# A change to a kernel

A Trainium2 kernel in Tile. Each change is traced through the code before it is run; then its result is given, and at the end why.

## The inputs

From the reference program:

~~~python
D_MODEL = 1024
BATCH = 1
SEQ = 256
DEPTH = 2
BLOCK_Q = 128
EPS = 1e-6
NEG = -1e30
D_FF = 2816
MLA_HEADS = 8
MLA_Q_RANK = 256
MLA_KV_RANK = 128
MLA_NOPE = 64
MLA_ROPE = 32
MLA_V = 64
ROPE_THETA = 10000.0
SWA_HEADS = 8
SWA_KV_HEADS = 2
SWA_HD = 64
SWA_WINDOW = 128
NSA_HEADS = 8
NSA_KV_HEADS = 2
NSA_HD = 64
NSA_CMP_LEN = 32
NSA_CMP_STRIDE = 16
NSA_CMP_HIDDEN = 128
NSA_SEL_LEN = 64
NSA_TOPK = 16
NSA_WINDOW = 512
NSA_FORCE = 1e4
DIFF_HEADS = 4
DIFF_HD = 64
N_BUCKETS = 32
MAX_DIST = 128
N_BIAS_HEADS = SWA_HEADS + NSA_HEADS + DIFF_HEADS
N_BRANCH = 4
BRANCH_W = 512
IN_COLS = sum(COL_SIZES)
N_MIXERS = 2
N_ATTN_LAYERS = (DEPTH + 1) // 2
N_RET_LAYERS = DEPTH // 2
NORM_EPS = 1e-6
N_NORMS = 6
DILATED_GROUPS = ((128, 1), (512, 4), (2048, 16))
N_GROUPS = len(DILATED_GROUPS)
H_A = 16
DH_A = 64
D_A = H_A * DH_A
ATTN_IN_COLS = N_GROUPS * 3 * D_A
BLK = 64
NEG_INF = -1e30
NUM_BUCKETS = 32
REL_MAX_DISTANCE = 1024
H_R = 4
DK_R = D_MODEL // H_R
D_V = H_R * DV_R
def setup_inputs(seed=0):
    out = dict(first_inputs(seed))
    for name, value in second_inputs(seed + 1).items():
        if name != "x":
            out[name + "_2"] = value
    return out
def setup_inputs(seed=0):
    import zlib
    import numpy as np
    out = dict(_drawn_inputs(seed))
    spreads = {}
    factors = {'mla_q_norm': 5.474, 'swa_sinks': 3.882}
    for name, (base, spread) in spreads.items():
        noise = np.random.default_rng([zlib.crc32(name.encode()), seed]).standard_normal(out[name].shape)
        drawn = base * np.exp(spread * noise) if base else spread * noise
        out[name] = jnp.asarray(drawn.astype(out[name].dtype))
    for name, factor in factors.items():
        out[name] = (out[name] * factor).astype(out[name].dtype)
    return out
~~~

## The kernel

This version passes the check below. Parts that the changes do not touch are left out, as marked.

~~~python
import math
from collections import deque
from contextlib import ExitStack
from itertools import islice
import numpy as np
import concourse.bass as bass
import concourse.bacc as bacc
import concourse.tile as tile
from concourse import mybir
from concourse.bass_utils import run_bass_kernel_spmd
FT = mybir.dt.float32
FR = mybir.dt.float32r
BF = mybir.dt.bfloat16
AF = mybir.ActivationFunctionType
OP = mybir.AluOpType
AX = mybir.AxisListType
S, D, DFF = 256, 1024, 2816
P = 128
KC = D // P
KF = DFF // P
# ... lines 21 to 61 left out
    for c0, rel, ok in ((0, off, np.abs(off) <= 64), (512, 2 * d, (d % 2 == 0) & (np.abs(d) < 128)),
                        (768, 2 * d, (d % 8 == 0) & (np.abs(d) < 128))):
# ... lines 64 to 83 left out
class Weave:
    def __init__(self):
        self.main, self.aux = deque(), deque()
    def add(self, *gens):
        self.main.extend(gens)
# ... lines 89 to 95 left out
    def fill(self, ns=math.inf):
        self.step(self.aux)
        while ns > 0 and (n := self.step(self.main)) is not None:
# ... lines 99 to 101 left out
            self.step(self.main)
    def drain(self):
        self.fill()
        while self.step(self.aux) is not None:
            pass
# ... lines 107 to 112 stand in the diff
        self.const = pool("const", bufs=1)
        self.ring = pool("ring", bufs=3)
        self.act = pool("act", bufs=1)
        self.nrm = pool("nrm", bufs=2)
        self.psum = pool("psum", bufs=8, space=bass.MemoryType.PSUM)
        self.dram = pool("dram", bufs=1, space=bass.MemoryType.DRAM)
        nc = self.nc
        self.ident = self.const.tile([P, P], FT, name="ident")
        nc.sync.dma_start(self.ident, a["c_ident"])
        self.mhalf = self.const.tile([P, 8], FT, name="mhalf")
        nc.gpsimd.memset(self.mhalf, -0.5)
        self.h = [self.act.tile([P, D], FT, name=f"h{t}") for t in range(2)]
# ... lines 125 to 129 left out
    def bank(self, tag):
        return self.psum.tile([P, 512], FT, tag=tag, name="bank", bufs={"a": 3, "s": 3, "o": 2}[tag])
    def unit(self, parts, n, fix=None, moves=None, place=None):
        nc = self.nc
        w = self.ring.tile([P, 2048], FT, tag="w", name="w")
        hi, lo = (place(x) if place else self.ring.tile([P, 2048], FR, tag=x, name=x) for x in ("hi", "lo"))
        for dst, src in parts(w):
# ... lines 137 to 142 left out
        for dst, src in moves:
            nc.scalar.activation(dst(hi), src(w), AF.Copy)
            nc.vector.tensor_sub(dst(lo), src(w), dst(hi).bitcast(FT))
        return hi, lo
    def unit_kc(self, src, k, c, place=None, cuts=1):
        n = k // cuts
        hi, lo = self.unit(lambda w: [(w[:, i * c:(i + n) * c].rearrange("p (k c) -> p k c", k=n), src[:, i:i + n])
                                      for i in range(0, k, n)], k * c, place=place)
        v = lambda t: t[:, :k * c].rearrange("p (k c) -> p k c", k=k)
        return v(hi), v(lo)
    def mm3(self, out, s, m, start, stop):
        (sh, sl), (mh, ml) = s, m
        self.mm(out, sh, mh, start, False)
        self.mm(out, sh, ml, False, False)
        self.mm(out, sl, mh, False, stop)
    def mm(self, out, s, m, start=True, stop=True):
        i = self.nc.tensor.matmul(out, s, m, start=start, stop=stop)
        name = out.tensor.name
        if start and name in self.last:
            self.tc.add_manual_dep(i.ins, self.last[name], NOSYNC)
        self.last[name] = self.newest = i.ins.name
    def split(self, dst, sl, src):
        hi, lo = dst
# ... lines 166 to 172 stand in the diff
        nc = self.nc
        r = self.nrm.tile([P, 1], FT, tag=tag, name="rstd", bufs=4)
        nc.vector.scalar_tensor_tensor(r, ss[:, 0:1], EPS, ss[:, 1:2], op0=OP.add, op1=OP.add)
        nc.gpsimd.tensor_tensor(r, r, self.mhalf[:, 0:1], op=OP.pow)
        return r
    def pow_rstd(self, x):
        self.nc.vector.tensor_scalar(x, x, EPS, None, op0=OP.add)
        self.nc.gpsimd.tensor_tensor(x, x, self.mhalf[:, :x.shape[1]], op=OP.pow)
    def meansq(self, x, acc, n, scale=1.0):
        junk = self.nrm.tile([P, 512], BF, tag="junk", name="junk", bufs=1)
        self.nc.scalar.activation(junk[:, :x.shape[1]], x, AF.Square, scale=scale / math.sqrt(n), accum_out=acc)
    def ss_tile(self, tag):
        return self.nrm.tile([P, 2], FT, tag=tag, name="ss", bufs=4)
    def half(self, c):
        return slice(512 * c, 512 * c + 512)
    def h_stats(self, t, c):
        if c == 0:
            self.ss[t] = self.ss_tile("ssh")
        self.meansq(self.h[t][:, self.half(c)], self.ss[t][:, c:c + 1], D)
    def xT_tiles(self):
        hi = self.act.tile([P, KC, S], FR, tag="xhi", name="xhi")
        lo = self.act.tile([P, KC, S], FR, tag="xlo", name="xlo")
        return hi, lo
    def norm_T(self, t, g, xT):
        nc = self.nc
        r = self.rstd(self.ss[t])
        U = []
# ... lines 200 to 206 left out
    def to_T(self, u, xT, k0, t, behind=None):
        nc = self.nc
        n = u.shape[1] // P
        ps = self.bank("s")
        for j in range(n):
            i = nc.tensor.transpose(ps[:, P * j:P * j + P], u[:, P * j:P * j + P], self.ident)
            if behind:
                self.tc.add_manual_dep(i.ins, behind, NOSYNC)
        self.split(xT, (slice(None), slice(k0, k0 + n), slice(t * P, t * P + P)),
                   ps[:, :P * n].rearrange("p (k c) -> p k c", k=n))
    def swiglu_p(self, G, U, n):
        nc = self.nc
        th = self.ffn.tile([P, 512], FT, tag="th", name="th")
# ... lines 220 to 224 left out
    def ffn_phase(self, x_gain, wg, wu, wd, finish, ahead, meanwhile=None, first=False):
        tc, nc = self.tc, self.nc
        with tc.tile_pool(name="ffn", bufs=2) as self.ffn:
            place = lambda x: self.ffn.tile([P, 2048], FR, tag="unit" + x, name=x, bufs=2)
            xT, self.xT = self.xT, None
            if xT is None:
                xT = self.xT_tiles()
# ... lines 232 to 235 left out
            pT = (self.ffn.tile([P, KF, S], FR, tag="pThi", name="pThi", bufs=1),
                  self.ffn.tile([P, KF, S], FR, tag="pTlo", name="pTlo", bufs=1))
# ... lines 238 to 272 left out
    def rows_out(self, yT, nk, src, finish, last=4, tags="os", place=None, even=False):
# ... lines 274 to 278 left out
        for k in range(0, nk - last, 2):
            u = self.unit_kc(src(k, 2), 2, D)
# ... lines 281 to 285 left out
        U = [self.unit_kc(src(k, 2), 2, D, place if place and k >= nk - (2 if even else 4) else None) for k in range(nk - last, nk, 2)]
        ks = range(nk - last, nk)
        order = [(0, c, k) for k in ks for c in range(2)] if even else [(0, c, k) for c in range(2) for k in ks]
        order += [(1, c, k) for k in ks[:-2] for c in range(2)] + [(1, c, k) for c in range(2) for k in ks[-2:]]
        for i, (t, c, k) in enumerate(order):
            mul(U[(k - ks[0]) // 2], k % 2, k, t, c)
            if k == nk - 1:
# ... lines 293 to 295 left out
    def add_scaled(self, scale):
        def finish(t, c, acc):
            h = self.h[t][:, self.half(c)]
            self.nc.vector.scalar_tensor_tensor(h, acc, scale, h, op0=OP.mult, op1=OP.add)
            self.h_stats(t, c)
        return finish
    def add_final(self, scale, final_gain, next_gain):
        nc = self.nc
        fg, g = self.gain(final_gain), self.gain(next_gain)
        xT = self.xT = self.xT_tiles()
        V, S2 = {}, {}
        def finish(t, c, acc):
            h = self.h[t][:, self.half(c)]
            nc.vector.scalar_tensor_tensor(h, acc, scale, h, op0=OP.mult, op1=OP.add)
            self.h_stats(t, c)
            v = V[c] = self.ffn.tile([P, 512], FT, tag="th", name="v")
            nc.vector.tensor_mul(v, h, fg[:, self.half(c)])
            if c == 0:
                S2[t] = self.ss_tile("ssf")
            self.meansq(v, S2[t][:, c:c + 1], D)
# ... lines 316 to 318 left out
            r2 = self.nrm.tile([P, 1], FT, tag="rstdf", name="r2", bufs=4)
            nc.vector.tensor_add(s2[:, 0:1], s2[:, 0:1], s2[:, 1:2])
            nc.vector.scalar_tensor_tensor(r2, s2[:, 0:1], r, r, op0=OP.mult, op1=OP.mult)
            self.pow_rstd(r2)
            nc.vector.tensor_mul(r2, r2, r)
            for c in range(2):
                u = self.nrm.tile([P, 512], FT, tag="u", name="u", bufs=2)
                nc.vector.scalar_tensor_tensor(u, V[c], r2, g[:, self.half(c)], op0=OP.mult, op1=OP.mult)
                self.to_T(u, xT, 4 * c, t)
                nc.scalar.activation(self.h[t][:, self.half(c)], V[c], AF.Copy, scale=r)
        return finish
    def add_normed(self, g, scale, weight, store=False):
        st = {}
# ... lines 332 to 380 left out
    def bias1(self):
# ... lines 382 to 392 left out
        self.mm(b[:20, :384], tab, oh)
# ... lines 394 to 402 left out
    def bcast(self, src, n, name, tag=None, pool=None):
        t = (pool or self.mx).tile([P, n], FT, tag=tag or name, name=name)
        self.nc.sync.dma_start(t, bass.AP(tensor=src.tensor, offset=src.offset, ap=[[0, P], [1, n]]))
        return t
    def stats(self):
        return tuple(self.mx.tile([P, 2, 8], FT, tag=x, name=x, bufs=3) for x in ("m", "den"))
    def softmax1(self, q, k, T, st, h, sink=None):
        nc = self.nc
        m, den = st
# ... lines 412 to 418 stand in the diff
            nc.scalar.activation(e[:, c], e[:, c], AF.Exp, bias=m[:, t, h:h + 1], scale=-1.0,
                                 accum_out=den[:, t, h:h + 1])
        return e
    def flip1(self, e):
# ... lines 423 to 442 stand in the diff
        w = y.shape[1] // n
# ... lines 444 to 450 stand in the diff
        rec = self.mx.tile([P, 2, 8], FT, tag="rec", name="rec", bufs=2)
        self.nc.vector.reciprocal(rec, den)
        for t in range(2):
            y = self.y_tile()
            self.scaled_heads(y, O[t], rec[:, t])
            self.to_T(y, yT, 0, t)
    def project(self, w, c, xT, b, j, k0=0, nk=KC, first=True, last=True):
        o = b[:, 256 * j:256 * j + 256]
        for k in range(nk):
            self.mm3(o, (w[0][:, k, c], w[1][:, k, c]), (xT[0][:, k0 + k], xT[1][:, k0 + k]),
                     first and k == 0, last and k == nk - 1)
    def tok_lead(self, units, width, xT, t):
        b = self.bank("a")
        ts = slice(t * P, t * P + P)
        for i, u in enumerate(units):
            for k in range(4):
                self.mm3(b[:, :width], (xT[0][:, 4 * i + k, ts], xT[1][:, 4 * i + k, ts]),
                         (u[0][:, k, :width], u[1][:, k, :width]), i == 0 and k == 0, i == 1 and k == 3)
        return b
    def unit4(self, parts, c, fix=None):
        v = lambda t: t[:, :4 * c].rearrange("p (k c) -> p k c", k=4)
        hi, lo = self.unit(lambda w: parts(v(w)), 4 * c, None if fix is None else lambda w: fix(v(w)))
        return v(hi), v(lo)
    def mix1(self, l):
        tc, nc, a, weave = self.tc, self.nc, self.a, self.weave
        with tc.tile_pool(name="mix", bufs=1) as self.mx:
            mx = self.mx
            win = a["w_in"][l]
            xT = self.xT_tiles()
            g = self.gain(a["norm_g"][l, 1])
            for t in range(2):
                self.norm_T(t, g, xT)
# ... lines 483 to 497 stand in the diff
                    parts = lambda w: [(w.rearrange("p (k g c) -> p k g c", k=8, g=2)[:, :, g],
                                        cols(c0 + 256 * g + 128 * i, c0 + 256 * g + 128 * i + 128)) for g in range(2)]
                    move = lambda j: (lambda x: x.rearrange("p (j k g c) -> p j k g c", j=2, k=8, g=2)[:, j],
                                      lambda x: x.rearrange("p (k g j c) -> p j k g c", j=2, k=8, g=2)[:, j])
                    u = tuple(x.rearrange("p (j k c) -> p j k c", j=2, k=8)
                              for x in self.unit(parts, 2048, None, [move(0), move(1)]))
                    b = self.bank("a")
                    for j in range(2):
                        for k in range(KC):
                            self.mm3(b[:, 256 * j:256 * j + 256], tuple(x[:, j, k] for x in u),
                                     (xT[0][:, k], xT[1][:, k]), k == 0, k == KC - 1)
                        yield 2600
                    nc.scalar.activation(qT[:, 2 * i:2 * i + 2], b.rearrange("p (j c) -> p j c", j=2), AF.Copy,
                                         scale=-0.125)
            def keys(name, srcs):
                n = len(srcs)
                wv = lambda w: w[:, :1024 * n].rearrange("p (k g c) -> p k g c", k=8, g=n)
                u = self.unit(lambda w: [(wv(w)[:, :, i], cols(c, c + 128)) for i, c in enumerate(srcs)], 1024 * n)
                b = self.bank("a")
                for j in range(n):
                    for k in range(KC):
                        self.mm3(b[:, 256 * j:256 * j + 256], tuple(wv(x)[:, k, j] for x in u),
                                 (xT[0][:, k], xT[1][:, k]), k == 0, k == KC - 1)
                    yield 2600
                x = R[name] = mx.tile([P, n, S], FT, tag=name, name=name)
                nc.vector.tensor_copy(x, b[:, :256 * n].rearrange("p (j c) -> p j c", j=n))
            def mla_in():
# ... lines 525 to 527 left out
                U = [self.unit4(lambda w, i=i: [(w[:, :, 0:416], rows(i, 0, 416))], 448, swap) for i in range(2)]
# ... lines 529 to 531 left out
                cT = R["cT"] = tuple(mx.tile([P, 3, S], FR, tag="cT" + s, name="cT" + s) for s in ("hi", "lo"))
                B = []
                for t in range(2):
# ... lines 535 to 537 left out
                    parts = ((0, 256), (256, 128))
# ... lines 539 to 554 left out
                krt = mx.tile([P, 1, S], FT, tag="krt", name="krt")
# ... lines 556 to 560 left out
                x = mx.tile([P, 2, S], FT, tag="rot", name="rot")
# ... lines 562 to 564 left out
            def mla_up():
                cT, kT = R["cT"], R["kT"]
                def uq_parts(w):
                    wv = w.rearrange("p (k h c) -> p k h c", k=2, h=8)
                    src = a["mla_w_uq"][l].rearrange("(k p) (h c) -> p k h c", p=P, h=8)
# ... lines 570 to 607 left out
            def diff_in():
                dqk = R["dqk"] = mx.tile([P, 2, 4, S], FT, tag="q8", name="dqk")
                for i in range(4):
                    u = self.unit_kc(cols(2488 + 256 * i, 2744 + 256 * i), KC, 256)
                    b = self.bank("a")
                    for j in range(2):
                        self.project(u, slice(128 * j, 128 * j + 128), xT, b, j)
                        yield 2600
                    nc.scalar.activation(dqk[:, i // 2, 2 * (i % 2):2 * (i % 2) + 2],
                                         b.rearrange("p (j c) -> p j c", j=2), AF.Copy, scale=-0.125 if i < 2 else 1.0)
            merged = mx.tile([P, KC, S], FT, name="merged")
            TH = {}
            def gate(i, cs=range(0, D, 256)):
                wg = a["w_gate"][l, i]
                for c in cs:
                    u = self.unit_kc(wg[:, c:c + 256].rearrange("(k p) c -> p k c", p=P), KC, 256)
                    b = self.bank("a")
                    for j in range(2):
                        self.project(u, slice(P * j, P * j + P), xT, b, j)
                        yield 2600
                    th = TH[i, c] = mx.tile([P, 512], FT, tag="th", name="th", bufs=4)
# ... lines 629 to 640 stand in the diff
                        self.project(u, slice(c0, c0 + P), yT, b, j, 0, 4)
                    ms = merged[:, c // P:c // P + 2]
                    mf = ms.rearrange("p k c -> p (k c)")
                    if i == first:
                        nc.vector.scalar_tensor_tensor(mf, th, 1.0, b, op0=OP.add, op1=OP.mult)
                    else:
                        nc.vector.scalar_tensor_tensor(th, th, 1.0, b, op0=OP.add, op1=OP.mult)
                        nc.vector.tensor_add(mf, mf, th)
                    if mT is not None:
                        self.split(mT, (slice(None), slice(c // P, c // P + 2)), ms)
                    yield 2600
            first = 1
# ... lines 653 to 663 stand in the diff
            tiles = {}
            def bias(h):
                if h not in tiles:
# ... lines 667 to 695 stand in the diff
            T = self.bias1_tile(20, 1)
            qT, kT, v = R["qT"], R["kT"], R["v"]
            def mla(h):
                hs = slice(64 * h, 64 * h + 64)
                return (lambda: self.softmax1(qT[0:96, h], kT[0:96, h], T[:, 0], st_a, h),
                        self.flip1, lambda e: self.pv1(e, (v[0][:, hs], v[1][:, hs]), O_a, hs))
            self.attend([mla(h) for h in range(8)], 3600)
            weave.drain()
            yT = self.yT_tiles()
# ... lines 705 to 739 stand in the diff
            lp = self.bcast(a["diff_lambda"][l], 256, "lp", "cg").rearrange("p (i d) -> p i d", i=4)
            lam = mx.tile([P, 4], FT, name="lam")
            for i in range(2):
                nc.vector.tensor_tensor_reduce(lp[:, 2 * i], lp[:, 2 * i], lp[:, 2 * i + 1], 1.0, 0.0,
                                               OP.mult, OP.add, accum_out=lam[:, i:i + 1])
            nc.scalar.activation(lam[:, 0:2], lam[:, 0:2], AF.Exp)
            nc.vector.tensor_sub(lam[:, 2:3], lam[:, 0:1], lam[:, 1:2])
            nc.vector.tensor_scalar(lam[:, 2:3], lam[:, 2:3], lam_init, None, op0=OP.add)
# ... lines 748 to 754 stand in the diff
                                       2 * h + i) for i in range(2)]
                    ds = st_d[1][:, :, 2 * h:2 * h + 2]
                    nc.vector.reciprocal(ds, ds)
                    nc.vector.tensor_scalar(ds[:, :, 1], ds[:, :, 1], lam[:, 2:3], None, op0=OP.mult)
                    for t, c in enumerate((slice(0, 128), slice(128, 384))):
                        nc.vector.tensor_scalar(E[1][:, c], E[1][:, c], ds[:, t, 1:2], None, op0=OP.mult)
                        nc.vector.scalar_tensor_tensor(E[0][:, c], E[0][:, c], ds[:, t, 0:1], E[1][:, c],
                                                       op0=OP.mult, op1=OP.subtract)
                    return E[0]
                hs = slice(P * h, P * h + P)
                return weights, self.flip1, lambda e: self.pv1(e, (vd[0][:, hs], vd[1][:, hs]), O_d, hs)
            self.attend([diff(h) for h in range(4)], 7500)
            yT = self.yT_tiles()
            Y = []
            for t in range(2):
                y = self.y_tile()
                Y.append(y)
                x = mx.tile([P, 512], FT, tag="rot", name="x")
                r = mx.tile([P, 4], FT, tag="rd", name="r", bufs=2)
                nc.scalar.activation(x, O_d[t], AF.Square, scale=P ** -0.5)
                nc.vector.tensor_reduce(r, x.rearrange("p (h d) -> p h d", h=4), axis=AX.X, op=OP.add)
                self.pow_rstd(r)
                nc.vector.tensor_scalar(r, r, 1.0 - lam_init, None, op0=OP.mult)
                self.scaled_heads(y, O_d[t], r, 4)
                yv = y.rearrange("p (h d) -> p h d", h=4)
                nc.vector.tensor_tensor(yv, yv, sub[:, None, :].to_broadcast([P, 4, P]), op=OP.mult)
            for t in range(2):
                weave.fill(5000 - 2500 * t)
                self.to_T(Y[t], yT, 0, t, self.newest)
            self.debug("yd", yT)
            weave.drain()
# ... lines 786 to 792 stand in the diff
        nc.sync.dma_start(cm, a["c_cmask"])
        w2 = mx.tile([P, 2, 64], FT, name="w2")
        nc.sync.dma_start(w2, a["nsa_cmp_w2"][l].rearrange("i h d -> h i d"))
        for i in range(2):
# ... lines 797 to 801 left out
            nc.tensor.transpose(b[:, 0:16], ps, self.ident[0:16, 0:16])
            nc.vector.tensor_copy(B[:, :, 30], b[:, 0:16])
            for r in range(2):
                for g in range(2):
                    src = nkv[64 * g:64 * g + 64, i]
                    sv = bass.AP(tensor=src.tensor, offset=src.offset + r, ap=[src.ap[0], [2, 16], [16, 15]])
# ... lines 808 to 821 left out
            nc.vector.tensor_scalar(x[:, :, 0:15], hb[:, 0:30].rearrange("p (g c) -> p g c", g=2), pos, None, op0=OP.add)
            nc.vector.tensor_mul(y, x, x)
            nc.vector.tensor_scalar(y, y, 0.044715, 1.0, op0=OP.mult, op1=OP.add)
            nc.vector.tensor_mul(y, y, x)
            nc.scalar.activation(y, y, AF.Tanh, scale=math.sqrt(2.0 / math.pi))
            nc.vector.scalar_tensor_tensor(y, y, 1.0, x, op0=OP.add, op1=OP.mult)
            nc.vector.tensor_scalar(y, y, 0.5, None, op0=OP.mult)
            H.append(y)
        b = self.bank("s")
        for g in range(2):
            self.mm(b[64 * g:64 * g + 64, 0:16], w2[:, 0], H[0][:, g])
# ... lines 833 to 836 left out
        yield 0
        hr = mx.tile([P, 2, 4, 16], FT, name="hr")
        nc.vector.tensor_copy(hr, H[1][:, :, None, :].to_broadcast([P, 2, 4, 16]))
        b = self.bank("s")
# ... lines 841 to 849 stand in the diff
            for j in range(4):
                c = P * t + 32 * j
                self.mm(SC[:, c:c + 32], nq[:, j, t * P:t * P + P], kc.rearrange("p g c -> p (g c)"))
        yield 0
        s = mx.tile([P, 2, 8, 16], FT, name="s")
        mask = lambda i: cm[:, i, :, None, :].to_broadcast([P, 2, 8, 16])
        mn = mx.tile([P, 2, 8], FT, name="mn")
        col = lambda x: x[:, :, :, None].to_broadcast([P, 2, 8, 16])
        for g in range(2):
            nc.vector.tensor_tensor(s[:, :, 4 * g:4 * g + 4],
                                    SC[:, :256].rearrange("p (t j g c) -> p g t j c", t=2, j=4, g=2)[:, g],
                                    mask(1)[:, :, 0:4], op=OP.add)
        nc.vector.tensor_reduce(mn, s, axis=AX.X, op=OP.min)
        nc.vector.tensor_tensor(s, s, col(mn), op=OP.subtract)
        nc.scalar.activation(s, s, AF.Exp, scale=-1.0)
        nc.vector.tensor_tensor(s, s, mask(0), op=OP.mult)
        nc.vector.tensor_reduce(mn, s, axis=AX.X, op=OP.add)
        nc.vector.tensor_scalar(mn, mn, 1.0, None, op0=OP.max)
        nc.vector.reciprocal(mn, mn)
        nc.vector.tensor_mul(mn, mn, gv[:, :, :, 0])
        nc.vector.tensor_tensor(s, s, col(mn), op=OP.mult)
        yield 0
# ... lines 872 to 886 stand in the diff
            n = yT[0].shape[1]
            x = self.mx.tile([P, n, S], FT, name="dbg")
            self.nc.vector.tensor_tensor(x, yT[0].bitcast(FT), yT[1].bitcast(FT), op=OP.add)
            self.nc.sync.dma_start(d, x)
    def mix2(self, l):
        post = self.gain(self.a["norm_gains_2"][l, 3], self.fin)
        with self.tc.tile_pool(name="mix2", bufs=2) as self.mx:
            (self.retention if l else self.dilated)(l, post)
    def bias2(self):
        nc, a = self.nc, self.a
        p = self.ffn
# ... lines 898 to 906 left out
        nc.tensor.transpose(b[:32, :48], tab, self.ident[:48, :48])
        tT = p.tile([32, 48], FT, name="tT", bufs=1)
        nc.vector.tensor_copy(tT, b[:32, :48])
        for c0, pieces in ((0, [(0, 512)]), (512, [(1, 256), (2, 256)])):
# ... lines 911 to 927 left out
    def dilated(self, l, post):
        tc, nc, a, mx, weave = self.tc, self.nc, self.a, self.mx, self.weave
        w = a["attn_w_in_2"][0]
        xT = self.xT_tiles()
# ... lines 932 to 936 left out
        yT = tuple(mx.tile([P, KC, S], FR, tag="yT" + s, name="yT", bufs=1) for s in ("hi", "lo"))
# ... lines 938 to 941 left out
        V, QK = {}, {}
        def values(qt, groups=range(3)):
            for gr in groups:
                u = self.unit_kc(cols(gr, 2, 256 * qt, 256), KC, 256)
                v = mx.tile([P, 2, 256], FT, tag=f"v{gr}", name="v")
                for t in range(2):
                    b = self.bank("a")
                    for k in range(KC):
                        s = tuple(x[:, k, t * P:t * P + P] for x in xT) if gr == 0 else tuple(x[:, k, t] for x in xP)
                        self.mm3(b[:, :256], s, (u[0][:, k], u[1][:, k]), k == 0, k == KC - 1)
                    nc.scalar.activation(v[:, t], b[:, :256], AF.Copy)
                    yield 2600
                V[qt, gr] = v
        def pair(qt, j, groups=range(3)):
            for gr in groups:
                v = lambda x: x.rearrange("p (k g c) -> p k g c", k=KC, g=2)
                u = self.unit(lambda w: [(v(w)[:, :, i], cols(gr, i, 256 * qt + 128 * j, 128)) for i in range(2)], 2048)
                b = self.bank("a")
                for i in range(2):
                    src = xT if i == 0 or gr == 0 else tuple(flat(x) for x in xP)
                    for k in range(KC):
                        self.mm3(b[:, 256 * i:256 * i + 256], tuple(v(x)[:, k, i] for x in u),
                                 (src[0][:, k], src[1][:, k]), k == 0, k == KC - 1)
                    yield 2600
                q, kk = (mx.tile([P, S], FT, tag=f"{n}{gr}", name=n) for n in ("q", "k"))
                nc.scalar.activation(q.rearrange("p (x a r) -> p x a r", x=2, r=2),
                                     b[:, :256].rearrange("p (a x r) -> p x a r", x=2, r=2), AF.Copy, scale=-0.125)
                nc.vector.tensor_copy(kk, b[:, 256:512])
                QK[qt, j, gr] = q, kk
        st, O, tiles = {}, {}, {}
# ... lines 972 to 987 left out
        def slot(qt, j, r, x):
# ... lines 989 to 991 left out
            def weights():
# ... lines 993 to 995 left out
                if r == 0 and x == 0:
                    st[qt, j] = mx.tile([P, 3, 2, 2], FT, tag="st", name="st")
                if x == 0:
                    tiles[r] = self.bias2_tile(4 * qt + hh)
                T = tiles[r]
# ... lines 1001 to 1006 left out
                m0, m1, den = (st[qt, j][:, i, r, x:x + 1] for i in range(3))
# ... lines 1008 to 1013 left out
            def flip(e):
                pt = self.bank("s")
                for i in range(4):
                    nc.tensor.transpose(pt[:, P * i:P * i + P], e[:, P * i:P * i + P], self.ident)
                eT = mx.tile([P, 512], FT, tag="eT", name="eT")
                nc.scalar.activation(eT, pt, AF.Copy)
                return eT
            def product(eT):
                if r == 0 and x == 0:
                    O[qt, j] = self.bank("o" if qt < 3 else "a")
                hs = slice(64 * hh, 64 * hh + 64)
                o = O[qt, j][:, 128 * x + 64 * r:128 * x + 64 * r + 64]
                v = [V[qt, i] for i in range(3)]
                for i, vi in enumerate((v[1][:, x, hs], v[2][:, x, hs], v[0][:, 0, hs], v[0][:, 1, hs])):
                    self.mm(o, eT[:, P * i:P * i + P], vi, i == 0, i == 3)
                if r == 1 and x == 1:
                    finish(qt, j)
            return weights, flip, product
        def reorder():
            for t in range(2):
                for i in range(2):
                    src, dst = ([x[:, :, P * t:P * t + P].rearrange("p k (a x r) -> p k x a r", x=2, r=2)[:, :, i]
# ... lines 1036 to 1046 left out
        slots = [slot(qt, j, r, x) for qt in range(4) for j in range(2) for r in range(2) for x in range(2)]
        self.attend(slots, lambda i: 5600 if i < 28 else 1300)
        weave.add(out)
        weave.drain()
    def decays(self):
        nc = self.nc
        src = self.a["ret_decay_logit_2"]
# ... lines 1054 to 1074 left out
    def retention(self, l, post):
        tc, nc, a, mx = self.tc, self.nc, self.a, self.mx
        w = a["ret_w_in_2"][0]
        xT = self.xT_tiles()
# ... lines 1079 to 1090 left out
        yT = tuple(mx.tile([P, 16, S], FR, tag="yT" + s, name="yT", bufs=1) for s in ("hi", "lo"))
        rows = lambda i, c0, c1: w[512 * i:512 * i + 512, c0:c1].rearrange("(k p) c -> p k c", p=P)
        cols = lambda c0, c1: w[:, c0:c1].rearrange("(k p) c -> p k c", p=P)
        def tok(c0):
            U = [self.unit_kc(rows(i, c0, c0 + 512), 4, 512) for i in range(2)]
            return [self.tok_lead(U, 512, xT, t) for t in range(2)]
        def values(h):
            v = tuple(mx.tile([P, 2, 512], FR, tag="v" + x, name="v", bufs=1) for x in ("hi", "lo"))
            for t, b in enumerate(tok(2048 + 512 * h)):
                self.split(v, (slice(None), t), b)
            return v
        def rotated(h, which):
            c0 = 1024 * which + 256 * h
# ... lines 1104 to 1108 left out
            A, B = (mx.tile([P, 2, S], FT, tag=f"rot{i}", name="rot", bufs=1) for i in range(2))
# ... lines 1110 to 1118 left out
                th = mx.tile([P, 512], FT, tag="th", name="th", bufs=4)
# ... lines 1120 to 1123 left out
        def weights(h, q, k):
            A = self.bank("s")
            for jt in range(2):
                for c in range(2):
                    self.mm(A[:, S * jt:S * jt + S], k[:, c, P * jt:P * jt + P], q[:, c], c == 0, c == 1)
            places = (((0, 256, 0, 0), (256, 384, 384, 0)), ((0, 128, 0, 128), (128, 384, 256, 0)))
            AD = []
            for d in range(2):
                x = mx.tile([P, 384], FT, tag="ad", name="ad", bufs=1)
                for c0, c1, a0, q0 in places[d]:
                    n = c1 - c0
                    nc.vector.tensor_mul(x[:, c0:c1], A[:, a0:a0 + n], DC[:, d, h, q0:q0 + n])
                y = tuple(mx.tile([P, 384], FR, tag=f"ad{s}{d}", name="ad", bufs=1) for s in ("hi", "lo"))
                self.split(y, slice(None), x)
                AD.append(y)
            return AD
# ... lines 1140 to 1174 left out
        self.weave.drain()
# ... lines 1176 to 1217 left out
~~~

## The check

Each version is built for the chip and then run in the instruction-level simulator with its race detector on. The run must end, and the outputs must be finite and agree with the reference within bounds. A version can fail by a data race, a semaphore race, a deadlock, NaN or inf, wrong values, a read of memory that it has not written, or a refusal by the build. The simulator fills memory that was never written with NaN and refuses most reads of bytes that still belong to an earlier tile. Tile gives a tile its slot at its first write; tiles of one tag take their slots in the order in which the code first writes them, while other ready work may be reordered; a deadlock over slots is found when the kernel is built. The race detector takes semaphore waits and drains, with what follows from them, as order. Queue order serves between TensorE's matmuls and transposes, except in the row-tile case below; on another engine it does not order a compute instruction's write after an earlier compute instruction's read, whatever the distance. It also counts as data races, when nothing orders them, two engines on one PSUM bank and 32-partition quadrant, reads included; two matmuls from different row tiles of one tiling mode into one bank and quadrant; and two Pool instructions in which different Q7 cores both read or both write the same 16 partitions, the cores being counted from each operand's start partition. A wait on an engine's compute instruction covers its earlier compute instructions. Most reads of SBUF or PSUM bytes last written under another tensor's name are refused, padding included.

## Change 1, to the kernel above

~~~diff
--- before.py
+++ after.py
@@ -107,6 +107,7 @@
 class Net:
     def __init__(self, ctx, tc, a, out):
         self.tc, self.nc, self.a, self.out = tc, tc.nc, a, out
+        self.flips = 0
         self.last, self.ss, self.fin, self.newest, self.xT = {}, {}, None, None, None
         self.weave = Weave()
         pool = self.pool = lambda name, **kw: ctx.enter_context(tc.tile_pool(name=name, **kw))
@@ -166,7 +167,7 @@
         self.nc.scalar.activation(hi[sl], src, AF.Copy)
         self.nc.vector.tensor_sub(lo[sl], src, hi[sl].bitcast(FT))
     def gain(self, src, pool=None):
-        g = (pool or self.nrm).tile([P, D], FT, tag="g", name="g", bufs=1 if pool else 2)
+        g = (pool or self.nrm).tile([P, D], FT, tag="g", name="g", bufs=1)
         self.nc.sync.dma_start(g, bass.AP(tensor=src.tensor, offset=src.offset, ap=[[0, P], [1, D]]))
         return g
     def rstd(self, ss, tag="rstd"):
@@ -412,7 +413,7 @@
         sc = self.bank("s")
         self.mm(sc[:, 0:128], q[:, 0:128], k[:, 0:128])
         self.mm(sc[:, 128:384], q[:, 128:256], k)
-        e = self.mx.tile([P, 384], FT, tag="e", name="e", bufs=4)
+        e = self.mx.tile([P, 384], FT, tag="e", name="e", bufs=3)
         for t, (c, Tc) in enumerate(((slice(0, 128), T[:, 128:256]), (slice(128, 384), T))):
             nc.vector.tensor_tensor_reduce(e[:, c], sc[:, c], Tc, 1.0, 3e38 if sink is None else sink,
                                            OP.add, OP.min, accum_out=m[:, t, h:h + 1])
@@ -423,20 +424,38 @@
         pt = self.bank("s")
         for j in range(3):
             self.nc.tensor.transpose(pt[:, P * j:P * j + P], e[:, P * j:P * j + P], self.ident)
-        eT = self.mx.tile([P, 384], FT, tag="eT", name="eT", bufs=2)
+        self.flips += 1
+        eT = self.mx.tile([P, 384], FT, tag="eT" + ("hi", "lo")[self.flips % 2], name="eT")
         self.nc.scalar.activation(eT, pt[:, :384], AF.Copy)
         return eT
     def pv1(self, eT, v, O, c):
         self.mm(O[0][:, c], eT[:, 0:128], v[0])
         self.mm(O[1][:, c], eT[:, 128:256], v[0], True, False)
         self.mm(O[1][:, c], eT[:, 256:384], v[1], False, True)
+    def scaled(self, e, r):
+        self.nc.vector.tensor_scalar(e[:, 0:128], e[:, 0:128], r[:, 0:1], None, op0=OP.mult)
+        self.nc.vector.tensor_scalar(e[:, 128:384], e[:, 128:384], r[:, 1:2], None, op0=OP.mult)
+        return e
+    def flip2(self, i, e):
+        if i == 0:
+            self.pair = tuple(self.mx.tile([P, 2, 384], FR, tag="eT" + x, name="eT" + x) for x in ("hi", "lo"))
+        pt = self.bank("s")
+        for j in range(3):
+            self.nc.tensor.transpose(pt[:, P * j:P * j + P], e[:, P * j:P * j + P], self.ident)
+        self.split(self.pair, (slice(None), i), pt[:, :384])
+    def pv2(self, o, g, w, start, stop):
+        v = lambda t: tuple(x[:, t, w, 64 * g:64 * g + P] for x in self.V)
+        e = lambda c0, c1: tuple(x[:, :, c0:c1] for x in self.pair)
+        o = o.rearrange("p (j c) -> p j c", j=2)
+        self.mm3(o, v(0), e(0, 256), start, False)
+        self.mm3(o[:, :, 128:256], v(1), e(256, 384), False, stop)
     def attend(self, slots, ns):
         late = None
         for i, (weights, flip, product) in enumerate(slots + [(None,) * 3]):
             e = weights() if weights else None
             eT = late[0](late[2]) if late else None
             self.weave.fill(ns(i) if callable(ns) else ns)
-            if late:
+            if late and late[1]:
                 late[1](eT)
             late = (flip, product, e)
     def scaled_heads(self, y, O, r, n=8):
@@ -444,7 +463,8 @@
         self.nc.vector.tensor_tensor(y.rearrange("p (h d) -> p h d", h=n), O.rearrange("p (h d) -> p h d", h=n),
                                      r[:, :, None].to_broadcast([P, n, w]), op=OP.mult)
     def y_tile(self):
-        return self.mx.tile([P, 512], FT, tag="y", name="y", bufs=2)
+        self.flips += 1
+        return self.mx.tile([P, 512], FT, tag="eT" + ("hi", "lo")[self.flips % 2], name="y")
     def yT_tiles(self):
         return tuple(self.mx.tile([P, 4, S], FR, tag="yT" + s, name="yT" + s) for s in ("hi", "lo"))
     def finish_y(self, O, den, yT):
@@ -483,15 +503,15 @@
             rows = lambda i, c0, c1: win[512 * i:512 * i + 512, c0:c1].rearrange("(k p) c -> p k c", p=P)
             cols = lambda c0, c1: win[:, c0:c1].rearrange("(k p) c -> p k c", p=P)
             R = {}
-            def values(name, parts, width, n):
+            def values(parts, width, keep):
                 U = [self.unit4(lambda w, i=i: parts(i, w), width) for i in range(2)]
-                R[name] = []
                 for t in range(2):
-                    b = self.tok_lead(U, width, xT, t)
-                    v = mx.tile([P, n], FT, tag=f"{name}{t}", name=name)
-                    nc.scalar.activation(v[:, :width], b[:, :width], AF.Copy)
-                    R[name].append(v)
+                    keep(t, self.tok_lead(U, width, xT, t))
                     yield 10 * width
+            def keep_v(t, b):
+                v = mx.tile([P, 512], FT, tag=f"v{t}", name="v")
+                nc.scalar.activation(v, b, AF.Copy)
+                R.setdefault("v2", []).append(v)
             def heads_q(name, c0):
                 qT = R[name] = mx.tile([P, 4, S], FT, tag="q4", name="qT", bufs=2)
                 for i in range(2):
@@ -629,12 +649,17 @@
                     nc.scalar.activation(th, b, AF.Tanh, scale=0.5)
             def branch(i, yT, mT=None):
                 wb = a["w_branch"][l, i]
+                def parts(w, c):
+                    if i in (1, 2):
+                        return [(w[64 * g:64 * g + 64], wb[256 * g:256 * g + 256, c:c + 512].rearrange("(k p) c -> p k c", p=64))
+                                for g in range(2)]
+                    return [(w, wb[:, c:c + 512].rearrange("(k p) c -> p k c", p=P))]
                 for c in range(0, D, 256):
                     if (i, c) not in TH:
                         yield from gate(i, [c])
                     th = TH[i, c]
                     if c % 512 == 0:
-                        u = self.unit_kc(wb[:, c:c + 512].rearrange("(k p) c -> p k c", p=P), 4, 512)
+                        u = self.unit4(lambda w: parts(w, c), 512)
                     b = self.bank("a")
                     for j in range(2):
                         c0 = c % 512 + P * j
@@ -653,11 +678,22 @@
             def vparts(i, w):
                 return [(w[:, :, 0:128], rows(i, 1056, 1184)), (w[:, :, 128:256], rows(i, 2080, 2208)),
                         (w[:, :, 256:408], rows(i, 2336, 2488))]
-            weave.add(values("vv", vparts, 408, 408), keys("sk", [928]), heads_q("sq", 416))
+            V = self.V = tuple(mx.tile([P, 2, 3, 192], FR, name="V" + x) for x in ("hi", "lo"))
+            for x in V:
+                nc.vector.memset(x[:, :, :, 64:128].bitcast(FT), 0.0)
+            gates = mx.tile([P, 2, 24], FT, name="gates")
+            def keep_vv(t, b):
+                v = lambda x: x[:, t].rearrange("p w (s d) -> p w s d", s=3)[:, :, 0:3:2]
+                src = b[:, :384].rearrange("p (w g d) -> p w g d", w=3, g=2)
+                nc.scalar.activation(v(V[0]), src, AF.Copy)
+                nc.vector.tensor_sub(v(V[1]), src, v(V[0]).bitcast(FT))
+                nc.scalar.activation(gates[:, t], b[:, 384:408], AF.Tanh, scale=0.5)
+            weave.add(values(vparts, 408, keep_vv), keys("sk", [928]), heads_q("sq", 416))
             weave.drain()
-            sq, sk, vv = R["sq"], R["sk"], R["vv"]
-            nsink = self.bcast(a["swa_sinks"][l], 8, "nsink")
-            nc.vector.tensor_scalar(nsink, nsink, -1.0, None, op0=OP.mult)
+            sq, sk = R["sq"], R["sk"]
+            sink = self.bcast(a["swa_sinks"][l], 8, "sink")
+            nsink = mx.tile([P, 8], FT, name="nsink")
+            nc.vector.tensor_scalar(nsink, sink, -1.0, None, op0=OP.mult)
             weave.add(mla_in(), keys("nkv", [1696, 1824]), heads_q("nq", 1184), mla_up(), keys("nk", [1952, 2208]))
             st = self.stats()
             O = [self.bank("o") for _ in range(2)]
@@ -667,29 +703,30 @@
                     t = self.bias1_tile(h, 2)
                     tiles[h], tiles[h + 1] = t[:, 0], t[:, 1]
                 return tiles[h]
+            yT = self.yT_tiles()
+            def pair(h, i, w, weights, start, stop):
+                g, p = h // 4, h % 4 // 2
+                def product(e):
+                    self.pv2(O[p], g, w, start, stop)
+                    if stop is True:
+                        self.split(yT, (slice(None), slice(2 * p, 2 * p + 2)), O[p].rearrange("p (j c) -> p j c", j=2))
+                return [(lambda j=j: weights(h + j), lambda e, j=j: self.flip2(j, e), (None, product)[j]) for j in range(2)]
             def swa(h):
                 g, j = divmod(h, 4)
                 gs = slice(64 * g, 64 * g + 64)
-                hs = slice(64 * h, 64 * h + 64)
-                return (lambda: self.softmax1(sq[gs, j], sk[gs, 0], bias(h), st, h, nsink[:, h:h + 1]),
-                        self.flip1, lambda e: self.pv1(e, (vv[0][:, gs], vv[1][:, gs]), O, hs))
-            self.attend([swa(h) for h in range(8)], 4500)
-            m, den = st
-            nc.vector.tensor_tensor(m, m, nsink[:, None, :].to_broadcast([P, 2, 8]), op=OP.subtract)
-            nc.scalar.activation(m, m, AF.Exp)
-            nc.vector.tensor_add(den, den, m)
-            yT = self.yT_tiles()
-            self.finish_y(O, den, yT)
+                e = self.softmax1(sq[gs, j], sk[gs, 0], bias(h), st, h, nsink[:, h:h + 1])
+                r = mx.tile([P, 2], FT, tag="r", name="r", bufs=2)
+                nc.scalar.activation(r, st[0][:, :, h], AF.Exp, bias=sink[:, h:h + 1])
+                nc.vector.tensor_add(r, r, st[1][:, :, h])
+                nc.vector.reciprocal(r, r)
+                return self.scaled(e, r)
+            self.attend([x for p in range(2) for g in range(2) for x in pair(4 * g + 2 * p, 0, 0, swa, g == 0, g == 1)], 4500)
             self.debug("yb", yT)
             weave.drain()
-            gates = mx.tile([P, 2, 24], FT, name="gates")
-            for t in range(2):
-                nc.scalar.activation(gates[:, t], vv[t][:, 384:408], AF.Tanh, scale=0.5)
             nc.vector.tensor_scalar(gates, gates, 0.5, 0.5, op0=OP.mult, op1=OP.add)
             gv = gates.rearrange("p t (h i) -> p t h i", i=3)
             nq, nk = R["nq"], R["nk"]
-            OC = []
-            weave.aux.append(self.compressed(l, R["nkv"], nq, gv, OC))
+            weave.aux.append(self.compressed(l, R["nkv"], nq, gv, R))
             weave.add(branch(1, yT))
             st_a = self.stats()
             O_a = [self.bank("o") for _ in range(2)]
@@ -705,35 +742,28 @@
             self.finish_y(O_a, st_a[1], yT)
             self.debug("ya", yT)
             dvp = lambda i, w: [(w, rows(i, 3512, 4024))]
-            weave.add(diff_in(), values("v", dvp, 512, 512), branch(0, yT))
-            yT2 = None
-            for hf in range(2):
-                st_s, st_w = self.stats(), self.stats()
-                O_s, O_w = self.bank("o"), self.bank("o")
-                views = [[o.rearrange("p (t c) -> p t c", t=2)[:, t] for t in range(2)] for o in (O_s, O_w)]
-                def nsa(h, i):
+            weave.add(diff_in(), values(dvp, 512, keep_v), branch(0, yT))
+            O = [self.bank("o") for _ in range(2)]
+            st = [self.stats() for _ in range(2)]
+            def nsa(i):
+                def weights(h):
                     g, j = divmod(h, 4)
                     gs = slice(64 * g, 64 * g + 64)
-                    vs = slice(128 + 128 * i + 64 * g, 192 + 128 * i + 64 * g)
-                    return (lambda: self.softmax1(nq[gs, j], nk[gs, i], bias(8 + h), (st_s, st_w)[i], j), self.flip1,
-                            lambda e: self.pv1(e, (vv[0][:, vs], vv[1][:, vs]), views[i], slice(64 * j, 64 * j + 64)))
-                self.attend([nsa(4 * hf + j, i) for j in range(4) for i in range(2)], 3900)
-                if hf:
-                    weave.drain()
-                    yT2 = self.yT_tiles()
-                for i, s in enumerate((st_s, st_w)):
-                    nc.vector.reciprocal(s[1][:, :, 0:4], s[1][:, :, 0:4])
-                    nc.vector.tensor_mul(s[1][:, :, 0:4], s[1][:, :, 0:4], gv[:, :, 4 * hf:4 * hf + 4, 1 + i])
-                for t in range(2):
-                    x = mx.tile([P, 512], FT, tag="rot", name="x")
-                    for i, (s, o) in enumerate(((st_s, O_s), (st_w, O_w))):
-                        self.scaled_heads(x[:, 256 * i:256 * i + 256], views[i][t], s[1][:, t, 0:4], 4)
-                    oc = OC[t][:, 256 * hf:256 * hf + 256]
-                    nc.vector.tensor_add(oc, oc, x[:, 0:256])
-                    nc.vector.tensor_add(oc, oc, x[:, 256:512])
-            yT = yT2
-            for t in range(2):
-                self.to_T(OC[t], yT, 0, t)
+                    e = self.softmax1(nq[gs, j], nk[gs, i], bias(8 + h), st[i], h)
+                    r = mx.tile([P, 2], FT, tag="r", name="r", bufs=2)
+                    nc.vector.reciprocal(r, st[i][1][:, :, h])
+                    nc.vector.tensor_mul(r, r, gv[:, :, h, 1 + i])
+                    return self.scaled(e, r)
+                return weights
+            self.attend([x for p in range(2) for g in range(2) for i in range(2)
+                         for x in pair(4 * g + 2 * p, i, 1 + i, nsa(i), g + i == 0, False)], 3900)
+            weave.drain()
+            yT = self.yT_tiles()
+            for p in range(2):
+                for j in range(2):
+                    self.mm(O[p][:, 256 * j:256 * j + 256], R["cv"][:, 2 * p + j].rearrange("p g d -> p (g d)"),
+                            R["cp"].rearrange("p t q -> p (t q)"), False, j == 1)
+                self.split(yT, (slice(None), slice(2 * p, 2 * p + 2)), O[p].rearrange("p (j c) -> p j c", j=2))
             self.debug("yc", yT)
             weave.add(branch(2, yT), gate(3))
             lam_init = 0.8 - 0.6 * math.exp(-0.3 * l)
@@ -748,7 +778,7 @@
             sub = self.bcast(a["diff_subln"][l], P, "sub", "cq")
             O_d = [self.bank("o") for _ in range(2)]
             st_d = self.stats()
-            dqk, vd = R["dqk"], R["v"]
+            dqk, vd = R["dqk"], R["v2"]
             def diff(h):
                 def weights():
                     E = [self.softmax1(dqk[64 * i:64 * i + 64, 0, h], dqk[64 * i:64 * i + 64, 1, h], bias(16 + h), st_d,
@@ -786,7 +816,7 @@
             mT = self.xT_tiles()
             weave.add(branch(3, yT, mT), self.rows_out(mT, KC, rows_of(a["w_o"][l]), self.add_scaled(0.5)))
             weave.drain()
-    def compressed(self, l, nkv, nq, gv, OC):
+    def compressed(self, l, nkv, nq, gv, R):
         nc, a, mx = self.nc, self.a, self.mx
         H = []
         cm = mx.tile([P, 2, 2, 16], FT, name="cm")
@@ -841,9 +871,10 @@
         self.mm(b[:, 0:64], hr.rearrange("p g r c -> p (g r c)"), w2[:, 1])
         bd = mx.tile([P, 8], FT, name="bd")
         nc.sync.dma_start(bd, a["c_bd"])
-        V = mx.tile([P, 8, 64], FT, tag="krt", name="V")
-        nc.vector.tensor_tensor(V, b[:, None, 0:64].to_broadcast([P, 8, 64]), bd[:, :, None].to_broadcast([P, 8, 64]),
-                                op=OP.mult)
+        V = R["cv"] = mx.tile([P, 4, 2, 64], FT, tag="krt", name="V")
+        for g in range(2):
+            nc.vector.tensor_tensor(V[:, :, g], b[:, None, 0:64].to_broadcast([P, 4, 64]),
+                                    bd[:, 4 * g:4 * g + 4, None].to_broadcast([P, 4, 64]), op=OP.mult)
         yield 0
         SC = self.bank("s")
         for t in range(2):
@@ -872,15 +903,9 @@
         b = self.bank("s")
         for t in range(2):
             nc.tensor.transpose(b[:, P * t:P * t + P], s[:, t].rearrange("p h c -> p (h c)"), self.ident)
-        pT = mx.tile([P, 2, P], FT, name="pT")
+        pT = R["cp"] = mx.tile([P, 2, P], FT, name="pT")
         nc.vector.tensor_copy(pT, b[:, :256].rearrange("p (t q) -> p t q", t=2))
         yield 0
-        for t in range(2):
-            b = self.bank("s")
-            self.mm(b, pT[:, t], V.rearrange("p h d -> p (h d)"))
-            o = mx.tile([P, 512], FT, tag="cT" + ("hi", "lo")[t], name="oc")
-            nc.scalar.activation(o, b, AF.Copy)
-            OC.append(o)
     def debug(self, name, yT):
         if "dbg" in self.a and name in self.a["dbg"]:
             d = self.a["dbg"][name]
~~~

### Trace

1. The hunks in order.
 - `Net.__init__`: a counter `flips`.
 - `gain`: tag "g" in pool `nrm` drops from 2 slots to 1 when no pool is passed.
 - `softmax1`: tag "e" drops from 4 slots to 3.
 - `flip1`, `y_tile`: their tiles move to tags "eThi"/"eTlo", alternating by `flips`, one slot each.
 - New `scaled`, `flip2`, `pv2`; `attend` skips a product that is None.
 - `values`/`keep_v`/`keep_vv`: V tiles `[P,2,3,192]` FR hi and lo, zeroed middle columns, and `gates` filled straight from PSUM.
 - `branch`: weight rows permuted for i = 1, 2.
 - SWA and NSA: `pair`, banks `O[0..1]`, yT written by `split`, new `r`, `sink`, `nsink` tiles.
 - `compressed`: `R["cv"]` `[P,4,2,64]` and `R["cp"]` replace OC.

2. V contents. `keep_vv` takes `b[:, :384]` as (w g d) with w=3, g=2. `vparts` puts columns 0:128 (SWA), 128:256 and 256:384 there, then gates at 384:408. The destination is `[:, :, 0:3:2]` of three 64-wide pieces, so g=0 lands at 0:64 and g=1 at 128:192; the memset covers 64:128. Every byte of V is written before `pv2` reads it, since `weave.drain()` precedes the attend. For g=0 `pv2` reads 0:128 = [v0 | 0]; for g=1 it reads 64:192 = [0 | v1]. The memset goes through `.bitcast(FT)` into a tile read as FR. Zero is unchanged by rounding, so the value is safe. Whether the builder wants an FR-typed writer cannot be read from the printed lines, and the Trainium skill does not say.

3. `flip2`/`pv2`. The transposed e has columns 0:128 = keys 0 × q0, 128:256 = keys 0 × q1, 256:384 = keys 1 × q1. `v(0)` times `e(0,256)` gives 2×256 = 512 columns, one full bank; `v(1)` times `e(256,384)` adds to `o[:, :, 128:256]`. The first start covers all 512 columns and 128 partitions, so all has_written bits of that bank are set. For SWA, `g == 0` starts and `g == 1` stops. For NSA, only `g + i == 0` starts. The accumulation is consistent.

4. Attend order. Slot 0 weights; slot 1 weights, flip2(0), no product; slot 2 weights, flip2(1), product; slot 3 weights, flip2(0) with a new pair. The old pair's last matmuls precede the new pair's first write in code, so its single slot is released in time. `flip1` and `y_tile` share those tags later. Could the two `Y` tiles in the diff phase take one slot? Two consecutive `y_tile` calls flip parity, so they land in different tags. Closed.

5. Normalisation. `sc` is negated scores, m is the minimum, and the sink term is `exp(m + sink)`, which `AF.Exp, bias=sink[:, h:h + 1]` gives; the old form was m − nsink. `r[:, 0:1]` scales e 0:128 (q tile 0) and `r[:, 1:2]` scales 128:384 (q tile 1). For NSA, r = gv/den. Only written columns of `st` are read.

6. Head layout. O[p] row 64g+d, column block j is head 4g+2p+j, so yT chunk k=2p+j holds heads k and 4+k. `branch` reads `wb[256 * g:256 * g + 256]` as (k p) with p=64: row 64(4g+k)+d onto partition 64g+d, chunk k. It agrees. The compressed term: `cv[:, 2p+j]` as (g d) masks by `bd[:, 4g+k]`, times `cp` (t q), gives the same rows and columns. `start=False` adds onto O. `R["cv"]` and `R["cp"]` exist after the MLA drain. Closed.

7. Tag "e" with 3 slots. The diff slot holds the previous E[0] and two new ones, three in all; the previous E[1] is last read inside its own `weights`. If the fourth tile had to wait for the first, the transposes that release it depend on no later e, and "s" has three banks for two scores plus one transpose. It does not close a cycle.

8. Stats: tag bufs=3. SWA, st_a and st[0] fill them; st[1] reuses SWA's, which is finished. Bias tiles: the orders 0,4,2,6 and 8,12,10,14 always begin at an even head and never return to a pair. Closed.

9. Tag "g" with 1 slot. Who holds two gains at once? In `add_final`: `fg, g = self.gain(final_gain), self.gain(next_gain)`. No pool is passed, so both are pool `nrm`, tag "g". The first write of fg is its DMA, which takes the only slot. The first write of g is the next DMA and needs that slot, so it waits until all readers of fg are done.

10. The readers of fg: `nc.vector.tensor_mul(v, h, fg[:, self.half(c)])`, for (t,c) = (0,0), (0,1), (1,0), (1,1), as `rows_out`'s `order` puts t=0 before t=1. The readers of g: `nc.vector.scalar_tensor_tensor(u, V[c], r2, g[:, self.half(c)], ...)`, first for t=0. V is keyed by c only, so t=0's V must be consumed in code before t=1 overwrites the entries.

11. Could reordering save it, by running t=1's fg reads before t=0's u? Those reads write `v = V[c] = self.ffn.tile([P, 512], FT, tag="th", name="v")`. `ffn` is opened with `bufs=2`, and `v` names no bufs. The two slots hold V[0], V[1] of t=0. They free only after t=0's u is computed and the Copy into h is done. So: g's DMA waits for fg's release; fg's release waits for t=1's `tensor_mul`; that waits for a "th" slot; that slot waits for t=0's u; u waits for g's DMA. The cycle is closed under every schedule. With 2 slots of "g" both gains were resident and no cycle existed.

12. Is `add_final` reached? Its call stands in left-out lines. Its own line `xT = self.xT = self.xT_tiles()` is the producer for `xT, self.xT = self.xT, None` in `ffn_phase`, whose following `if xT is None` shows that a handed-over xT is expected. There is a boundary that applies a final gain and the next gain. Use is therefore strongly suggested. The other gain users printed (`mix1`'s g, `post` with `self.fin`) hold one at a time in `nrm` or use another pool.

13. Weighing: the attention rewrite traces as correct, with the FR memset as a minor unknown for the builder. The "g" reduction gives a slot cycle through `add_final` and "th" that no reordering breaks, found while the kernel is built. The forecast is a deadlock.

Verdict before the run: it deadlocks (chance of passing: 7 in 100).

### Result

The version deadlocked.

~~~text
DeadlockException: Deadlock detected!
Tile g_15268 (needed by I-15269, InstDMACopy from kernel.py::171) is waiting for a slot of tag 'g' (without tag= or offset=, a tile's tag is its name) of pool 'nrm' (bufs=1); all of that tag's slots are held by g_15266.
Tile v_15715 (needed by I-15716, InstTensorTensor from kernel.py::313) is waiting for a slot of tag 'th' of pool 'ffn' (bufs=2); all of that tag's slots are held by v_15622, v_15648.
Tile w_16190 (needed by I-16193, InstDMACopy from kernel.py::138) is waiting for a slot of tag 'w' (without tag= or offset=, a tile's tag is its name) of pool 'ring' (bufs=3); all of that tag's slots are held by w_15809, w_16061, w_16122.
Tile hi_16123 (needed by I-16126, InstActivation from kernel.py::145) is waiting for a slot of tag 'hi' (without tag= or offset=, a tile's tag is its name) of pool 'ring' (bufs=3); all of that tag's slots are held by hi_15774, hi_15786, hi_15798.
If the tiles on a line above must be live at the same time, raise bufs= for their tag or give some of them another tag.
  line 1239, in kernel: with tile.TileContext(nc) as tc:
~~~

## Trying a fix

Steps 9 to 11 found this cycle: g_15268 waits for g_15266 at `bufs=1`, and v_15715 waits for v_15622 and v_15648 at `bufs=2`. The waits on w_16190 and hi_16123 are likely backed up behind it. A repair must end one gain's reads before the next gain's load.

~~~diff
--- before.py
+++ after.py
@@ -303,5 +303,5 @@
     def add_final(self, scale, final_gain, next_gain):
         nc = self.nc
-        fg, g = self.gain(final_gain), self.gain(next_gain)
+        G = {}
         xT = self.xT = self.xT_tiles()
         V, S2 = {}, {}
@@ -311,5 +311,7 @@
             self.h_stats(t, c)
             v = V[c] = self.ffn.tile([P, 512], FT, tag="th", name="v")
-            nc.vector.tensor_mul(v, h, fg[:, self.half(c)])
+            if c == 0:
+                G[0] = self.gain(final_gain)
+            nc.vector.tensor_mul(v, h, G[0][:, self.half(c)])
             if c == 0:
                 S2[t] = self.ss_tile("ssf")
@@ -323,4 +325,5 @@
             self.pow_rstd(r2)
             nc.vector.tensor_mul(r2, r2, r)
+            g = self.gain(next_gain)
             for c in range(2):
                 u = self.nrm.tile([P, 512], FT, tag="u", name="u", bufs=2)
~~~

Each row tile now loads the final gain, reads it for both halves, then loads the next gain and reads it for both `u` tiles. Every holder of tag "g" has its last reader in code before the next load, so one slot serves and no space is added. The risks are a left-out line between that names `fg` or `g`, another gain pair in unprinted code, and the float32r memset, which the deadlock may have hidden. A pass is more likely than not. Chance of passing: 70 in 100.

The patched version passed the check.

The run confirms that one "g" slot serves; the patched version was not run on a chip. The patch cures the fault and keeps the change. It gives up having both gains resident: each is loaded once per t, and a load waits for the other gain's reads. "A repair must end one gain's reads" is too strong: two "g" slots in `gain` would also break the cycle, untested. "Every holder" rests partly on left-out lines.

## Why change 1 failed

The deciding rule is from the message and the code: a tag with all its slots held makes its next tile wait. The same `add_final` lines stand in the passing kernel before the change, where `bufs=1 if pool else 2` kept both gains resident. The runs showed no second fault.

On a chip. The build stops while the instructions are being ordered, so no program exists and nothing reaches a chip.

The trace in hindsight. The forecast was right, and by the real cause. Steps 9 to 11 decided it, and they hold. Step 12 rested on left-out lines for the call of `add_final`; the message settles that it is reached. Step 10 took the condition before `r2` from left-out lines, and step 8 left the body of `bias1_tile` unseen. The doubt in step 2 about the memset through `.bitcast(FT)` is settled for this check: the patched version has the same line and passed. Its pass also agrees with steps 3 to 8.

To carry over. When a change lowers the slot count of a shared tag, look for a caller that holds more tiles of that tag at once than there are slots left, and follow the last reader of an earlier tile to see whether it waits, directly or through other slots, for a reader of the later tile.
